# A change to a kernel

A Trainium2 kernel in Tile for eight cores. Each change is traced through the code before it is run; then its result is given, and at the end why.

## The inputs

From the reference program:

~~~python
D_MODEL = 1024
BATCH = 1
SEQ = 256
DEPTH = 2
N_A_LAYERS = DEPTH // 2
N_B_LAYERS = DEPTH - N_A_LAYERS
HGRN_EXPAND = 128
HGRN_HEADS = D_MODEL // HGRN_EXPAND
HGRN_DK = HGRN_EXPAND
HGRN_DV = D_MODEL // HGRN_HEADS
HGRN_D_KEY = HGRN_HEADS * HGRN_DK
HGRN_D_VAL = HGRN_HEADS * HGRN_DV
HGRN_CHUNK = 64
NSA_HEADS = 16
NSA_KV_HEADS = 4
NSA_GROUP = NSA_HEADS // NSA_KV_HEADS
NSA_HEAD_DIM = D_MODEL // NSA_HEADS
NSA_Q_WIDTH = NSA_HEADS * NSA_HEAD_DIM
N_BRANCH = 3
CMP_BLOCK = 32
CMP_STRIDE = 16
CMP_HIDDEN = 256
SEL_BLOCK = 64
N_SELECT = 16
WINDOW = 512
Q_BLOCK = 128
ROPE_THETA = 10000.0
FFN_HIDDEN = -(-8 * D_MODEL // (3 * 256)) * 256
EPS = 1e-6
NEG_INF = -1e30
FORCE_SCORE = 1e9
kernel_name = 'yoco_hgrn2_nsa_hybrid'
_drawn_inputs = setup_float32
def setup_float32(seed: int = 0) -> dict:
    key = jax.random.key(0)
    ks = jax.random.split(key, 24)
    D = D_MODEL
    def nrm(k, shape, scale):
        return jax.random.normal(k, shape, jnp.float32) * scale
    def gain(k, shape):
        return 1.0 + nrm(k, shape, 0.02)
    return {
        'x': nrm(ks[0], (BATCH, SEQ, D), 1.0),
        'c': nrm(ks[1], (BATCH, D), 1.0),
        'ada_w': nrm(ks[2], (2 * DEPTH, D, 3 * D), 0.5 * D ** -0.5),
        'ada_b': nrm(ks[3], (2 * DEPTH, 3 * D), 0.02),
        'norm_mix': gain(ks[4], (DEPTH, D)),
        'norm_ffn': gain(ks[5], (DEPTH, D)),
        'hgrn_w_in': nrm(ks[6], (N_A_LAYERS, D, 2 * HGRN_D_KEY + 2 * HGRN_D_VAL), D ** -0.5),
        'hgrn_lower_bounds': nrm(ks[7], (N_A_LAYERS, HGRN_D_KEY), 0.5),
        'hgrn_out_norm': gain(ks[8], (N_A_LAYERS, HGRN_DV)),
        'hgrn_w_out': nrm(ks[9], (N_A_LAYERS, HGRN_D_VAL, D), HGRN_D_VAL ** -0.5),
        'kv_ada_w': nrm(ks[10], (D, 2 * D), 0.5 * D ** -0.5),
        'kv_ada_b': nrm(ks[11], (2 * D,), 0.02),
        'kv_norm': gain(ks[12], (D,)),
        'nsa_w_kv': nrm(ks[13], (D, 2 * N_BRANCH * NSA_KV_HEADS * NSA_HEAD_DIM), D ** -0.5),
        'nsa_k_norm': gain(ks[14], (N_BRANCH, NSA_HEAD_DIM)),
        'cmp_pos': nrm(ks[15], (2, CMP_BLOCK, NSA_HEAD_DIM), 0.1),
        'cmp_w1': nrm(ks[16], (2, CMP_BLOCK * NSA_HEAD_DIM, CMP_HIDDEN), (CMP_BLOCK * NSA_HEAD_DIM) ** -0.5),
        'cmp_w2': nrm(ks[17], (2, CMP_HIDDEN, NSA_HEAD_DIM), CMP_HIDDEN ** -0.5),
        'nsa_w_q': nrm(ks[18], (N_B_LAYERS, D, NSA_Q_WIDTH + N_BRANCH * NSA_HEADS), D ** -0.5),
        'nsa_q_norm': gain(ks[19], (N_B_LAYERS, NSA_HEAD_DIM)),
        'nsa_w_out': nrm(ks[20], (N_B_LAYERS, NSA_Q_WIDTH, D), NSA_Q_WIDTH ** -0.5),
        'ffn_w_in': nrm(ks[21], (DEPTH, D, 2 * FFN_HIDDEN), D ** -0.5),
        'ffn_w_out': nrm(ks[22], (DEPTH, FFN_HIDDEN, D), FFN_HIDDEN ** -0.5),
    }
def setup_float32(seed=0):
    import zlib
    import numpy as np
    out = dict(_drawn_inputs(seed))
    spreads = {}
    factors = {'norm_mix': 8.0,
     'norm_ffn': 6.905,
     'hgrn_out_norm': 8.0,
     'kv_ada_b': 8.0,
     'kv_norm': 24.347,
     'nsa_k_norm': 23.483,
     'cmp_pos': 26.454,
     'nsa_q_norm': 23.612}
    for name, (base, spread) in spreads.items():
        noise = np.random.default_rng([zlib.crc32(name.encode()), seed]).standard_normal(out[name].shape)
        drawn = base * np.exp(spread * noise) if base else spread * noise
        out[name] = __import__('jax').numpy.asarray(drawn.astype(out[name].dtype))
    for name, factor in factors.items():
        out[name] = (out[name] * factor).astype(out[name].dtype)
    return out
def setup_inputs():
    return {k: jnp.asarray(v).astype(jnp.bfloat16) for k, v in setup_float32(0).items()}
~~~

## The kernel

This version passes the check below. Parts that the changes do not touch are left out, as marked.

~~~python
import numpy as np
from concourse import mybir
import concourse.bass as bass
F32 = mybir.dt.float32
F16 = mybir.dt.float16
BF = mybir.dt.bfloat16
AF = mybir.ActivationFunctionType
OP = mybir.AluOpType
AX = mybir.AxisListType
G8 = [list(range(8))]
EPS = 1e-6
NEG = -1e30
LE, SI = "natural_log_exp_and_others", "silu_and_others"
def input_shard_spec():
    c = ("core_a", "core_b", "hbm")
    return {
        "c": (None, c),
        "ada_w": (None, c, None),
        "kv_ada_w": (c, None),
        "hgrn_w_out": (None, None, c),
        "nsa_w_out": (None, None, c),
        "ffn_w_out": (None, c, None),
    }
def host_tables():
# ... lines 25 to 45 left out
    ident = np.eye(128, dtype=np.float32)
    bf = np.concatenate([lm.reshape(128, 384), cm.reshape(128, 64), tri, tri], axis=1).astype(ml_dtypes.bfloat16)
    f32 = np.concatenate([cos.reshape(128, 64), sin.reshape(128, 64), -sin.reshape(128, 64), valid], axis=1).astype(np.float32)
    return ident.astype(ml_dtypes.bfloat16), np.ascontiguousarray(bf), np.ascontiguousarray(f32)
def kernel(tc, ins, outs):
    nc = tc.nc
    E_ = mybir.EngineType
    tabs = [nc.inline_tensor(a, name=f"tab{i}") for i, a in enumerate(host_tables())]
    with tc.sbuf_pool(name="w", bufs=1) as wp, tc.sbuf_pool(name="s", bufs=1) as sp, tc.psum_pool(name="ps", bufs=1) as pp:
        with tc.manual_schedule(engines={E_.PE, E_.Activation, E_.DVE, E_.Pool, E_.SP}):
            spec = [("mr0", [128, 8, 16], F32), ("mr1", [128, 8, 32], F32), ("mr2", [128, 8, 32], F32), ("mr3", [128, 8, 32], F32)]
            spec += [(f"st{i}", [128, 8, 2], F32) for i in range(3)]
            spec += [(f"{n}{h}", [128, 8, 128], F16) for n in ("oG", "xG0", "rcv0", "xG1", "oH", "xG2", "rcv1") for h in "ab"]
            spec += [(f"outg{h}", [128, 8, 128], BF) for h in "ab"]
            dst = {n: sp.tile(shp, dt, name=n) for n, shp, dt in spec}
            with tc.collective(replica_groups=G8, shared_outs=[d[:] for d in dst.values()], sems=len(dst)) as cc:
                body(tc, nc, ins, outs, tabs, wp, sp, pp, cc, dst, dict(zip(dst, cc.sems)))
def body(tc, nc, ins, outs, tabs, wp, sp, pp, cc, dst, sems):
    V, S, PE, PO, SY = nc.vector, nc.scalar, nc.tensor, nc.gpsimd, nc.sync
    out = outs[0]
    def sb(shape, dt, name, tag=None):
        return sp.tile(shape, dt, name=name, tag=tag or name)
    def bank(i, shape, dt=F32):
        return pp.tile(shape, dt, name=f"bank{i}", tag=f"b{i}")
    def load(dst, src, after=None, eng=SY):
        i = eng.dma_start(out=dst, in_=src)
        if after is not None:
            tc.add_manual_dep(i.ins, after.ins.name, mybir.DependencyInfo(mybir.DependencyClass.Sync, mybir.DependencyReason.DATA), reason="load order")
        return i
# ... lines 75 to 77 left out
    ada2 = [wp.tile([128, 2, 3072], BF, name=f"ada{i}", tag=f"ada{i}") for i in range(2)]
# ... lines 79 to 91 left out
    hw = wp.tile([128, 8, 4, 128], BF, name="hw", tag="hw")
    hsrc = ins["hgrn_w_in"][0].rearrange("(k p) (q h c) -> p k q h c", p=128, q=4, h=8)
    def load_hw(q, k0, k1, after=None):
        load(hw[:, k0:k1, q], hsrc[:, k0:k1, q, bass.ds(pid, 1), :].rearrange("p k h c -> p k (h c)"), after=after)
# ... lines 96 to 106 left out
    A = sb([128, 3, 128], F16, "A")
# ... lines 108 to 111 left out
    PO.memset(pc[:], 0.0)
    vcz = sb([64, 128], F16, "vcz")
    PO.memset(vcz[:], 0.0)
    KKl = sb([128, 2, 288], F16, "KKl")
    PO.memset(KKl[:], 0.0)
    hcv = sb([128, 2, 64], F16, "hcv")
    PO.memset(hcv[:], 0.0)
    kcT = sb([128, 2, 16], F16, "kcT")
    PO.memset(kcT[:], 0.0)
    junk = [bank(7, [128, 512])]
    def W(n, c=512):
        for _ in range(n):
            PE.matmul(junk[0][:, 0:c], wsrc[:, 0:128], wsrc[:, 0:c], start=True, stop=True)
    def allgather(name, src, pat="R p f -> S p R f"):
        d = dst[name]
        n = cc.remote_dma_broadcast_einops(d[:], src[:], remote_sem=sems[name], repeat=pat)
        cc.wait_inc(sems[name], n, acquire=[d[:]])
        return d
    def gather2(name, src):
        return [allgather(name + "ab"[h], src[h]) for h in range(2)]
    def alltoall(name, src):
        d = dst[name]
        n = cc.remote_dma_broadcast_einops(d[:], src[:], remote_sem=sems[name], rearrange="R p S f -> S p R f")
        cc.wait_inc(sems[name], n, acquire=[d[:]])
        return d
# ... lines 137 to 149 left out
    def modpart(bk, cols):
        ps = bank(bk, [128, len(cols), 2])
        for i, (w, j) in enumerate(cols):
            PE.matmul(ps[:, i], w[:, j * 128:(j + 1) * 128], chl[:], start=True, stop=True)
        return ps
    ps0 = modpart(0, [(ada[0], j) for j in range(16)])
    mp0 = sb([128, 16], F32, "mp0")
    i_mp0 = V.tensor_reduce(mp0[:], ps0[:], axis=AX.X, op=OP.add)
    mr0 = allgather("mr0", mp0)
    PO.tensor_copy(id16[:], idb[:])
    W(3)
# ... lines 161 to 163 left out
    wkv = wp.tile([128, 8, 6, 64], BF, name="wkv")
    ksrc = ins["nsa_w_kv"].rearrange("(k p) (j h c) -> p k j h c", p=128, j=6, h=4)
    wq = wp.tile([128, 8, 128], BF, name="wq")
    wg48 = wp.tile([128, 8, 48], BF, name="wg48")
    def load_wkv(lo, hi, after=None):
        for s_, j in list(enumerate((2, 4, 0, 1, 3, 5)))[lo:hi]:
            load(wkv[:, :, s_], ksrc[:, :, j, bass.ds(pid // 2, 1), :].rearrange("p k h c -> p k (h c)"), after=after)
            after = None
    cw2 = wp.tile([128, 2, 2, 64], BF, name="cw2")
# ... lines 173 to 181 left out
    hwo = wp.tile([128, 8, 128], BF, name="hwo")
# ... lines 183 to 185 left out
    def load_fwi(l, ts=(0, 1), after=None):
        if len(fwi) == l:
            fwi.append(wp.tile([128, 8, 2, 352], BF, name=f"fwi{l}", tag="fwi0"))
        for t in ts:
            load(fwi[l][:, :, t], fsrc[l][:, :, t, bass.ds(pid, 1), :].rearrange("p k h m -> p k (h m)"), after=after)
    def load_fwo(l, after=None):
        wo = wp.tile([128, 3, 1024], BF, name=f"fwo{l}", tag="fwo0")
        load(wo[:, 0:2], ins["ffn_w_out"][l, 0:256].rearrange("(m p) d -> p m d", p=128), after=after)
        load(wo[0:96, 2], ins["ffn_w_out"][l, 256:352])
        fwo.append(wo)
    load_fwi(0)
    ss0 = sb([128, 2, 2], F32, "ss0")
    r0 = sb([128, 2], F32, "r0")
# ... lines 199 to 216 left out
    for k in range(8):
        for j in range(2):
            PE.matmul(psx[k // 2][:, k % 2, j * 128:(j + 1) * 128], xt[:, j, k * 128:(k + 1) * 128], dgx[:, j], start=True, stop=True)
    psv2 = bank(5, [128, 2, 128], BF)
    for j in range(2):
# ... lines 222 to 224 left out
    m0 = sb([128, 16], F32, "m0")
    V.tensor_reduce(m0[:], mr0[:].rearrange("p r c -> p c r"), axis=AX.X, op=OP.add)
    V.tensor_tensor(m0[:], m0[:], vT[:, 0:16], OP.add)
    gs0 = sb([128, 8], F32, "gs0")
# ... lines 229 to 236 left out
    def proj(bk, q):
        ps = bank(bk, [128, 256])
        for k in (0, 2, 1, 3, 4, 6, 5, 7):
            PE.matmul(ps[:], hw[:, k, q], hT[:, k], start=(k == 0), stop=(k == 7))
        return ps
    psf = proj(0, 1)
    psq = proj(6, 0)
# ... lines 244 to 258 left out
    N = Nx[:, 1:257]
    V.tensor_tensor_scan(N, ones2[:], spf[:], 0.0, OP.mult, OP.add)
    S.activation(cq[:], cq[:], AF.Exp, scale=-1.0)
    P = sb([128, 256], F32, "P")
# ... lines 263 to 267 left out
    X = sb([128, 8, 256], F16, "X", "D4")
    Dl = sb([128, 6, 256], F32, "Dl", "G6")
    spz = sb([128, 256], F32, "spz")
    def levels(eng, lo, hi):
        for l in range(lo, hi):
            b = (32, 16, 8, 4, 2, 1)[l]
            n = 128 // b
            gv = N.rearrange("p (n t b) -> p n t b", t=2, b=b)
            pv = P[:].rearrange("p (n t b) -> p n t b", t=2, b=b)
            dv = Dl[:, l].rearrange("p (n t b) -> p n t b", t=2, b=b)
            gm = gv[:, :, 0, b - 1:b].to_broadcast([128, n, b])
            eng.tensor_tensor(dv[:, :, 0], pv[:, :, 0], gm, OP.subtract)
            eng.tensor_tensor(dv[:, :, 1], gm, gv[:, :, 1], OP.subtract)
    def times_q(lo, hi):
        for l in range(lo, hi):
            b = 128 >> l
            xv = X[:, l].rearrange("p (n t b) -> p n t b", t=2, b=b)[:, :, 1]
            V.tensor_tensor(xv, xv, qb[:].rearrange("p (n t b) -> p n t b", t=2, b=b)[:, :, 1], OP.mult)
# ... lines 286 to 304 left out
    psD = bank(4, [128, 6, 2, 32])
    PE.matmul(psA[:, 0:128], X[:, 0, 0:128], X[:, 0, 128:256], start=True, stop=True)
    for j in range(2):
        PE.matmul(psA[0:64, 128 + j * 64:192 + j * 64], X[:, 1, j * 128:j * 128 + 64], X[:, 1, j * 128 + 64:j * 128 + 128], start=True, stop=True)
    W(3)
    for n in range(4):
        PE.matmul(psA[64 * (n % 2):64 * (n % 2) + 32, 256 + 32 * (n // 2):288 + 32 * (n // 2)], X[:, 2, n * 64:n * 64 + 32], X[:, 2, n * 64 + 32:n * 64 + 64], start=True, stop=True)
    for lv in (0, 1, 5, 2, 3, 4):
        for blk in range(8):
            j, i = blk // 4, blk % 4
            a, b = (X[:, 3 + lv], X[:, 3 + lv]) if lv < 5 else (kb[:], qb[:])
            PE.matmul(psD[32 * i:32 * i + 32, lv, j], a[:, blk * 32:blk * 32 + 32], b[:, blk * 32:blk * 32 + 32], start=True, stop=True)
    psm1 = modpart(2, [(ada[0], j) for j in range(16, 24)] + [(ada[1], j) for j in range(24)])
    vv = sb([128, 2, 128], F16, "vv")
# ... lines 319 to 330 left out
    with nc.allow_low_precision("sum of disjoint masked terms"):
        V.tensor_reduce(Ds[:].rearrange("p j t -> p (j t)"), Dm[:].rearrange("p l t -> p t l"), axis=AX.X, op=OP.add)
    for i in range(4):
        eng = V.tensor_copy if i % 2 else S.copy
        eng(A[32 * i:32 * i + 32, 0::2, 32 * i:32 * i + 32], Ds[32 * i:32 * i + 32])
    mp1 = sb([128, 32], F32, "mp1")
    i_mp1 = V.tensor_reduce(mp1[:], psm1[:], axis=AX.X, op=OP.add)
    mr1 = allgather("mr1", mp1)
    load_wkv(0, 1, i_mp1)
    S.activation(cg[:], cg[:], AF.Exp, scale=-1.0)
# ... lines 341 to 345 left out
    pso = bank(3, [128, 256])
    PE.matmul(pso[:, 0:128], vv[:, 0], A[:, 0], start=True, stop=True)
    PE.matmul(pso[:, 128:256], vv[:, 0], A[:, 1], start=True, stop=False)
    PE.matmul(pso[:, 128:256], vv[:, 1], A[:, 2], start=False, stop=True)
    sqo = sb([128, 256], BF, "sqo")
    og = sb([128, 256], F32, "og")
    rbo = sb([128, 256], F32, "rbo")
    oT = [sb([128, 128], F16, f"oT{h}") for h in range(2)]
    tk = [slice(0, 128), slice(128, 256)]
    psr = [bank((4, 6)[h], [128, 128]) for h in range(2)]
    for h in range(2):
        S.activation(sqo[:, tk[h]], pso[:, tk[h]], AF.Square)
        PE.matmul(psr[h][:], onesb, sqo[:, tk[h]], start=True, stop=True)
    V.tensor_tensor(og[:], pso[:], sgg[:], OP.mult)
    for h in range(2):
# ... lines 361 to 366 left out
    nwo = wp.tile([128, 8, 128], BF, name="nwo")
    nsrc = ins["nsa_w_out"][0].rearrange("(k p) c -> p k c", p=128)
    load(nwo[:, 0:4], nsrc[:, 0:4])
    md = sb([128, 112], F32, "md")
    V.tensor_reduce(md[:, 16:48], mr1[:].rearrange("p r c -> p c r"), axis=AX.X, op=OP.add)
    V.tensor_tensor(md[:, 16:48], md[:, 16:48], vT[:, 16:48], OP.add)
    gates = sb([128, 4], F32, "gates")
# ... lines 374 to 376 left out
    def scale_shift(i, sc, sh, gn):
        V.scalar_tensor_tensor(gsc[:, i], md[:, sc:sc + 8], 1.0, vT[:, gn:gn + 8], OP.add, OP.mult)
        V.tensor_copy(shc[:, i], md[:, sh:sh + 8])
# ... lines 380 to 382 left out
    def ffn_scaled(l, i, plan):
        if plan[0] is None:
            fws.append(wp.tile([128, 8, 704], F16, name=f"fws{l}", tag="ada0"))
        for k, eng in plan[1:]:
            src = fwi[l][:, k].rearrange("p t m -> p (t m)")
            if eng is S:
                S.activation(fws[l][:, k], src, AF.Copy, scale=gsc[:, i, k:k + 1])
            else:
                eng.tensor_scalar(fws[l][:, k], src, gsc[:, i, k:k + 1], None, OP.mult)
    fws = []
    ffn_scaled(0, 0, [None, (0, S), (1, V), (2, V), (3, V)])
    xh = [[sb([128, 128], F16, f"xh{i}{h}") for h in range(2)] for i in range(3)]
    toks = [slice(0, 128), slice(128, 256)]
    def new_x(ps, gi, xi, fill=None, between=None):
        gt = gates[:, gi:gi + 1]
        xg = []
        for h in range(2):
            if h == 1 and between is not None:
                between()
            V.scalar_tensor_tensor(xh[xi][h][:], ps[h][:], gt, xT[:, toks[h]] if xi == 0 else xh[xi - 1][h][:], OP.mult, OP.add)
            xg.append(allgather(f"xG{xi}" + "ab"[h], xh[xi][h]))
        sqh = sb([128, 256], BF, f"sqh{xi}", "sqh")
        pss = bank(6, [128, 2])
# ... lines 406 to 409 left out
        for h in range(2):
            PE.matmul(pss[:, h:h + 1], sqh[:, toks[h]], onesb[:, 0:1], start=True, stop=True)
        ssp = sb([128, 2], F32, f"ssp{xi}")
        i_s = S.copy(ssp[:], pss[:])
        st = allgather(f"st{xi}", ssp)
        if fill is not None:
            fill(1)
        return xg, st, (i_s if xi == 2 else i_)
    def rms(st, xi):
        r = sb([128, 2], F32, f"rx{xi}")
        V.tensor_reduce(r[:], st[:].rearrange("p r c -> p c r"), axis=AX.X, op=OP.add)
        S.activation(r[:], r[:], AF.Ln, scale=1.0 / 1024, bias=eps[:])
        S.activation(r[:], r[:], AF.Exp, scale=-0.5)
        return r
    def outproj(w, src, gi, xi, fill=None):
        ps = [bank((0, 1)[h], [128, 128]) for h in range(2)]
        for h in range(2):
            for k in range(8):
                PE.matmul(ps[h][:], w[:, k], src[h][:, k], start=(k == 0), stop=(k == 7))
        return new_x(ps, gi, xi, fill)
    bps = {}
    def ffn_bias(l, i, ms):
        if l not in bps:
            bps[l] = bank(2, [128, 3, 2, 64])
        for m in ms:
            M = 128 if m < 2 else 96
# ... lines 436 to 445 left out
    def fill0(part):
        if part == 0:
            ffn_scaled(0, 0, [1, (4, V), (5, V), (6, V), (7, V)])
            ffn_bias(0, 0, (0, 1))
            bc0.append(ffn_bias(0, 0, (2,)))
# ... lines 451 to 467 left out
    kvada = wp.tile([128, 2048], BF, name="kvada")
# ... lines 469 to 472 left out
    def ffn(l, xg, st, i, bc, mid):
# ... lines 474 to 482 left out
        for h in range(2):
            for m in range(3):
                M = 128 if m < 2 else 96
                ps = bank(3 * h + m, [128, 2, 128])
                for t in range(2):
                    for k in range(8):
                        PE.matmul(ps[0:M, t], fws[l][:, k, t * 352 + m * 128:t * 352 + m * 128 + M], xg[h][:, k], start=(k == 0), stop=(k == 7))
                pab[h, m] = ps
                if h == 0 and m == 2:
                    PE.matmul(prb[:], onesb, dg[:].rearrange("p a b -> p (a b)"), start=True, stop=True)
                    S.copy(rb[:], prb[:])
        for h in range(2):
            def last(m, M):
                V.scalar_tensor_tensor(u[h][0:M, m], t2s[m][0:M], bc[0:M, m, 1:2], t1s[m][0:M], OP.add, OP.mult)
            t1s, t2s = [], []
            for m in range(3):
                M = 128 if m < 2 else 96
# ... lines 500 to 512 left out
        for h in range(2):
            pay = sb([128, 8, 128], F16, f"pay{l}{h}", f"F{h}")
            pss = [bank(b_, [128, 4, 128]) for b_ in ((0, 1), (2, 3))[h]]
            for g in range(2):
                for c in range(4):
                    for m in range(2):
                        PE.matmul(pss[g][:, c], fwo[l][:, m, (4 * g + c) * 128:(4 * g + c + 1) * 128], u[h][:, m], start=(c == 0 and m == 0), stop=False)
            for g in range(2):
                for c in range(4):
                    PE.matmul(pss[g][:, c], fwo[l][0:96, 2, (4 * g + c) * 128:(4 * g + c + 1) * 128], u[h][0:96, 2], start=False, stop=(c == 3))
                eng = V.tensor_copy if g else S.copy
                i_ = eng(pay[:, 4 * g:4 * g + 4], pss[g][:])
# ... lines 525 to 530 left out
    for v, n in ((0, 2), (2, 1), (3, 1)):
        g = gq[:] if v < 2 else gk[:, v - 1]
        shp = [128, 2, n, 32]
        for h in range(2):
            sl, ot = slice(32 * h, 32 * h + 32), slice(32 - 32 * h, 64 - 32 * h)
            for o_, tt, gs in ((rc, t_cos, sl), (rs, t_nsin if h == 0 else t_sin, ot)):
                PO.tensor_tensor(o_[:, :, v:v + n, sl], tt.unsqueeze(2).to_broadcast(shp), g[:, gs].unsqueeze(1).unsqueeze(1).to_broadcast(shp), OP.mult)
    gkq = sb([16, 64], F32, "gkq")
    PO.tensor_tensor(gkq[:], gk[0:16, 0], gq[0:16], OP.mult)
    def mid0():
        psv3 = bank(6, [128, 64], BF)
        PE.transpose(psv3[:, 0:56], vec2[:], idb[0:56, 0:56])
        S.copy(vT[:, 128:184], psv3[:, 0:56])
        for a in range(2):
            PO.tensor_copy(vb[:, a], vT[:, (48, 128)[a]:(48, 128)[a] + 16])
            PO.tensor_copy(vg[:, a], vT[:, (104, 144)[a]:(104, 144)[a] + 8])
        PO.tensor_copy(posb[:].rearrange("p a b -> p (a b)"), vT[:, 152:184])
# ... lines 548 to 550 left out
    rcv = ffn(0, xg0, st0, 0, bc0[0], mid0)
    ps = modpart(6, [(ada[2], j) for j in range(16)] + [(kvada[:], j) for j in range(16)])
    W(1)
    S.preload_act_table_set(LE)
    mp2 = sb([128, 32], F32, "mp2")
    i_mp2 = V.tensor_reduce(mp2[:], ps[:], axis=AX.X, op=OP.add)
    mr2 = allgather("mr2", mp2)
    load(wg48[:], ins["nsa_w_q"][0].rearrange("(k p) c -> p k c", p=128)[:, :, 1024:1072], after=i_mp2)
    for a in range(2):
        PO.tensor_copy(KKl[:].rearrange("p v (n s) -> p v n s", s=16)[:, :, 17 * a, 0::2], posb[:, :, 8 * a:8 * a + 8])
    wS = wp.tile([128, 8, 512], F16, name="wS", tag="hw")
    wgS = wp.tile([128, 8, 6], F16, name="wgS")
# ... lines 563 to 568 left out
    md2 = sb([128, 2, 16], F32, "md2")
    xg, st1, i_x2 = new_x(ps2, 1, 1, None, lambda: V.tensor_reduce(md2[:].rearrange("p a b -> p (a b)"), mr2[:].rearrange("p r c -> p c r"), axis=AX.X, op=OP.add))
    V.tensor_tensor(md2[:], md2[:], vb[:], OP.add)
    V.scalar_tensor_tensor(gsc[:, 1:3], md2[:, :, 8:16], 1.0, vg[:], OP.add, OP.mult)
    V.tensor_copy(shc[:, 1:3], md2[:, :, 0:8])
    cw1 = wp.tile([128, 2, 16, 256], BF, name="cw1")
    load_wkv(5, 6, i_x2)
    after = None
    for v in range(2):
        load(cw1[:, v], ins["cmp_w1"][v].rearrange("(j p) h -> p j h", p=128), after=after)
        after = None
# ... lines 580 to 582 left out
    load(ada2[1][:, 1], ins["ada_w"][3])
    load_fwi(1, (0,))
    brow = sb([128, 518], F32, "brow")
    for k in range(8):
# ... lines 587 to 593 left out
    wg = wp.tile([128, 8, 3, 2], BF, name="wg")
# ... lines 595 to 598 left out
    for k in range(6):
        PO.tensor_scalar(wS[:, k, 384:512], wkv[:, k, 4:6].rearrange("p a b -> p (a b)"), gsc[:, 2, k:k + 1], None, OP.mult)
    psb = bank(1, [128, 256])
    def bias_mm(o, i, w):
        for k in range(8):
            PE.matmul(o, shc[:, i, k:k + 1].to_broadcast([128, 128]), w(k), start=(k == 0), stop=(k == 7))
    bias_mm(psb[:, 0:128], 1, lambda k: wq[:, k])
    bias_mm(psb[:, 128:256], 2, lambda k: wkv[:, k, 0:2].rearrange("p a b -> p (a b)"))
    S.copy(brow[:, 0:256], psb[:])
    pst = [bank((4, 2)[j], [128, 256]) for j in range(2)]
    r1 = rms(st1, 1)
    for k in range(8):
        src = wkv[:, k, 2:4].rearrange("p a b -> p (a b)")
        if k == 7:
            continue
        if k > 4:
            S.activation(wS[:, k, 256:384], src, AF.Copy, scale=gsc[:, 2, k:k + 1])
        else:
            V.tensor_scalar(wS[:, k, 256:384], src, gsc[:, 2, k:k + 1], None, OP.mult)
    for j in range(2):
        for k in range(8):
            PE.matmul(pst[j][:], xg[j][:, k], wS[:, k, 0:256], start=(k == 0), stop=(k == 7))
    PT = sb([128, 2, 4, 64], F16, "PT", "G6")
    KV = sb([128, 2, 2, 64], F16, "KV")
    vw = sb([128, 2, 2, 64], F16, "vw")
    gl = sb([128, 2, 6], F32, "gl")
    sqk = sb([128, 2, 4, 64], F32, "sqk", "F4")
    rn = sb([128, 2, 4], F32, "rn")
    rn16 = sb([128, 2, 4], F16, "rn16")
    pn = sb([128, 2, 4, 64], F16, "pn")
    ra = sb([128, 2, 4, 64], F16, "ra")
    rbb = sb([128, 2, 4, 64], F16, "rbb")
    qr = sb([128, 2, 2, 64], F16, "qr")
    kr = sb([128, 2, 2, 2, 64], F16, "kr")
    f2 = lambda a: a.rearrange("p v d -> p (v d)")
    def pt_qk(j):
        V.scalar_tensor_tensor(f2(PT[:, j]), pst[j][:, 0:256], r1[:, j:j + 1], brow[:, 0:256], OP.mult, OP.add)
        S.activation(f2(sqk[:, j]), f2(PT[:, j]), AF.Square)
    psB = bank(6, [128, 3, 134])
    pvv = []
    def proj_b():
        bias_mm(psB[:, 2, 0:128], 2, lambda k: wkv[:, k, 2:4].rearrange("p a b -> p (a b)"))
        bias_mm(psB[:, 2, 128:134], 1, lambda k: wg[:, k].rearrange("p a b -> p (a b)"))
        for j in range(2):
            for k in range(8):
                PE.matmul(psB[:, j, 0:128], xg[j][:, k], wS[:, k, 256:384], start=(k == 0), stop=(k == 7))
            for k in range(8):
                PE.matmul(psB[:, j, 128:134], xg[j][:, k], wgS[:, k], start=(k == 0), stop=(k == 7))
    def pt_kv():
        for j in range(2):
            V.scalar_tensor_tensor(f2(KV[:, j]), psB[:, j, 0:128], r1[:, j:j + 1], brow[:, 256:384], OP.mult, OP.add)
    def pt_g():
        for j in range(2):
            V.scalar_tensor_tensor(gl[:, j], psB[:, j, 128:134], r1[:, j:j + 1], brow[:, 384:390], OP.mult, OP.add)
        PO.tensor_scalar(ge[:].rearrange("p j b h -> p j (b h)"), gl[:], -1.0, 40.0, OP.mult, OP.min)
        S.activation(ge[:], ge[:], AF.Exp)
        PO.tensor_scalar(ge[:], ge[:], 1.0, None, OP.add)
    def proj_v(part):
        if part == 2:
            pvv.append(bank(5, [128, 3, 128]))
            bias_mm(pvv[0][:, 2], 2, lambda k: wkv[:, k, 4:6].rearrange("p a b -> p (a b)"))
        else:
            for k in range(8):
                PE.matmul(pvv[0][:, part], xg[part][:, k], wS[:, k, 384:512], start=(k == 0), stop=(k == 7))
    def pt_vw():
        ps = pvv[0]
        for j in range(2):
            V.scalar_tensor_tensor(f2(vw[:, j]), ps[:, j], r1[:, j:j + 1], brow[:, 390:518], OP.mult, OP.add)
    def red(j):
        V.tensor_reduce(rn[:, j], sqk[:, j], axis=AX.X, op=OP.add)
    def ln_exp(j):
        S.activation(rn[:, j], rn[:, j], AF.Ln, scale=1.0 / 64, bias=eps[:])
        S.activation(rn16[:, j], rn[:, j], AF.Exp, scale=-0.5)
    def p_n(j):
        V.tensor_tensor(pn[:, j], PT[:, j], rn16[:, j].unsqueeze(2).to_broadcast([128, 4, 64]), OP.mult)
    def rope(j, step):
        dup = lambda a: a.unsqueeze(2).to_broadcast([128, 2, 2, 64])
        if step == 0:
            (PO if j else V).tensor_tensor(ra[:, j], pn[:, j], rc[:, j], OP.mult)
        elif step == 1:
            V.tensor_tensor(rbb[:, j, :, 0:32], pn[:, j, :, 32:64], rs[:, j, :, 0:32], OP.mult)
        elif step == 2:
            V.tensor_tensor(rbb[:, j, :, 32:64], pn[:, j, :, 0:32], rs[:, j, :, 32:64], OP.mult)
        elif step == 3:
            V.tensor_tensor(qr[:, j], ra[:, j, 0:2], rbb[:, j, 0:2], OP.add)
        else:
            V.tensor_tensor(kr[:, j], dup(ra[:, j, 2:4]), dup(rbb[:, j, 2:4]), OP.add)
    ptc = [bank((3, 4)[v], [128, 256], F16) for v in range(2)]
    ptr = [bank(1, [128, 4, 128], F16)]
    qkT = [sb([128, 4, 128], F16, f"qkT{j}") for j in range(2)]
    def tr_c(j):
        for v in range(2):
            for l in range(2):
                PE.transpose(ptc[v][64 * l:64 * l + 64, j * 128:(j + 1) * 128], KV[:, j, v], id16[:])
    def tr_qk(j):
        if j:
            ptr.append(bank(7, [128, 4, 128], F16))
        PE.transpose(ptr[j][:, 3], f2(pn[:, j, 0:2]), id16[:])
        if j == 0:
            proj_v(2)
        PE.transpose(ptr[j][:, 0], f2(qr[:, j]), id16[:])
        for b in range(2):
            PE.transpose(ptr[j][:, 1 + b], kr[:, j, b].rearrange("p a b -> p (a b)"), id16[:])
    mx = sb([128, 2, 2, 2], F32, "mx")
    nmx = sb([128, 2, 2, 2], F32, "nmx")
    den = sb([128, 2, 2, 2], F32, "den")
    p0 = sb([128, 2, 2, 128], F16, "p0")
    p1 = sb([128, 2, 2, 256], F16, "p1")
    psS = {}
    def scores(j, hs_=(0, 1)):
        n = 128 * (j + 1)
        for h in hs_:
            ps = bank((0, 1, 2, 4)[2 * j + h], [128, 2, n])
            psS[j, h] = ps
            hs = slice(64 * h, 64 * h + 64)
            for b in range(2):
                for jk in range(j + 1):
                    PE.matmul(ps[:, b, jk * 128:(jk + 1) * 128], qkT[j][hs, 0], qkT[jk][hs, 1 + b], start=(b == 0 and jk == 0), stop=False)
            PE.matmul(ps[:, :, j * 128:(j + 1) * 128], idb[:], t_tri2, start=False, stop=True)
    def maxes(j, h, b=slice(0, 2), fill=lambda: None):
        V.tensor_reduce(mx[:, j, h, b], psS[j, h][:, b], axis=AX.X, op=OP.max)
        fill()
        V.tensor_scalar(nmx[:, j, h, b], mx[:, j, h, b], -0.125, None, OP.mult)
    def exps(j, hs_=(0, 1), bs=(0, 1)):
        for h in hs_:
            for b in bs:
                S.activation((p0, p1)[j][:, h, b], psS[j, h][:, b], AF.Exp, scale=0.125, bias=nmx[:, j, h, b:b + 1], accum_out=den[:, j, h, b:b + 1])
    def compress(psc, v):
        kv_ = KKl[:, v].rearrange("p (n s) -> p n s", s=16)
        for a in range(2):
            for j in range(16):
                rhs, o = (kv_[:, 0:16, 2 * j], psc[:, v, a, 0:16]) if j < 8 else (kv_[:, 2:18, 2 * j - 16], psc[:, v, a, 1:17])
                PE.matmul(o, cw1[:, v, j, a * 128:(a + 1) * 128], rhs, start=False, stop=(v == 1 and a == 1 and j == 15))
    ge = sb([128, 2, 3, 2], F32, "ge")
    proj_b()
    pt_qk(0)
    for k in range(6, 8):
        S.activation(wS[:, k, 384:512], wkv[:, k, 4:6].rearrange("p a b -> p (a b)"), AF.Copy, scale=gsc[:, 2, k:k + 1])
    red(0)
    ln_exp(0)
    pt_qk(1)
    p_n(0)
    red(1)
    ln_exp(1)
    for step in range(5):
        rope(0, step)
    tr_qk(0)
    S.copy(brow[:, 256:390], psB[:, 2])
    S.copy(brow[:, 390:518], pvv[0][:, 2])
    S.copy(qkT[0][:], ptr[0][:])
    pt_kv()
    W(1)
    tr_c(0)
    tr_c(1)
    p_n(1)
    rope(1, 0)
    for v, cp in ((0, S.copy), (1, V.tensor_copy)):
        cp(KKl[0:64, v, 16:272], ptc[v][0:64])
        cp(KKl[64:128, v, 16:271], ptc[v][64:128, 1:256])
    scores(0)
    pt_g()
    maxes(0, 0, fill=lambda: rope(1, 1))
    exps(0, (0,))
    rope(1, 2)
    maxes(0, 1, fill=lambda: rope(1, 3))
    rope(1, 4)
    psc = bank(3, [128, 2, 2, 17])
    PE.matmul(psc[:].rearrange("p v a c -> p (v a c)"), id16[:], pc[:].rearrange("p a b c -> p (a b c)")[:, 0:68], start=True, stop=False)
    compress(psc, 0)
    compress(psc, 1)
    tr_qk(1)
    exps(0, (1,))
    S.copy(qkT[1][:], ptr[1][:])
    proj_v(0)
    scores(1)
    gval = sb([128, 2, 2], F32, "gval")
    posh = sb([128, 4], F32, "posh")
    zc = sb([128, 4, 15], F32, "zc")
    ec = sb([128, 4, 15], F32, "ec")
    hc = sb([128, 2, 15], F16, "hc")
    coef = sb([128, 2, 2, 2], F32, "coef")
    dgc = sb([128, 8, 128], F16, "dgc")
    pT0 = sb([128, 2, 2, 128], F16, "pT0")
    pT1 = [sb([128, 2, 2, 128], F16, f"pT1{h}") for h in range(2)]
    def weigh(j, h, b, eng):
        eng.tensor_scalar(dgc[:, 4 * j + 2 * h + b], id16[:], coef[:, j, b, h:h + 1], None, OP.mult)
    psc4 = psc[:].rearrange("p v a c -> p (v a) c")
    V.tensor_reduce(posh[:], psc4[:, :, 0::16], axis=AX.X, op=OP.add)
    V.tensor_tensor(zc[:], psc4[:, :, 1:16], posh[:].unsqueeze(2).to_broadcast([128, 4, 15]), OP.add)
    V.tensor_scalar(ec[:], zc[:], -1.0, 40.0, OP.mult, OP.min)
    V.tensor_tensor(coef[:, 0], ge[:, 0, 1:3], den[:, 0].rearrange("p h b -> p b h"), OP.mult)
    V.reciprocal(gval[:], ge[:, :, 0])
    V.reciprocal(coef[:, 0], coef[:, 0])
    for h in range(2):
        for b in range(2):
            weigh(0, h, b, PO)
    PO.tensor_tensor(gval[:], gval[:], t_valid.unsqueeze(2).to_broadcast([128, 2, 2]), OP.mult)
    S.activation(ec[:], ec[:], AF.Exp)
    S.activation(ec[:], ec[:], AF.Ln, bias=1.0)
    S.activation(ec[:], ec[:], AF.Exp, scale=-1.0)
    maxes(1, 0, slice(0, 1), lambda: V.tensor_tensor(hc[:], zc[:, 0:2], ec[:, 0:2], OP.mult))
    exps(1, (0,), (0,))
    dup = lambda a: a.unsqueeze(2).to_broadcast([128, 2, 2, 15])
    V.tensor_tensor(hcv[:].rearrange("p a (d c) -> p a d c", d=2)[:, :, :, 0:15], dup(zc[:, 2:4]), dup(ec[:, 2:4]), OP.mult)
    maxes(1, 0, slice(1, 2))
    psc2 = bank(3, [128, 128])
    for a in range(2):
        PE.matmul(psc2[0:15, 0:64], hc[:, a], cw2[:, 0, a], start=(a == 0), stop=(a == 1))
    for a in range(2):
        PE.matmul(psc2[0:64, 64:128], hcv[:, a], cw2[:, 1, a], start=(a == 0), stop=(a == 1))
    ps = modpart(7, [(ada[2], j) for j in range(16, 24)] + [(ada[3], j) for j in range(24)])
    junk[0] = bank(7, [128, 512])
    kss = sb([16, 1], F32, "kss")
    kcj = sb([16, 64], F32, "kcj")
    kdg = sb([16, 16], F16, "kdg")
    kc = sb([16, 2, 64], F16, "kc")
    S.activation(kcj[0:15], psc2[0:15, 0:64], AF.Square, accum_out=kss[0:15])
    S.activation(kss[0:15], kss[0:15], AF.Ln, scale=1.0 / 64, bias=eps[0:15])
    S.activation(kss[0:15], kss[0:15], AF.Exp, scale=-0.5)
    S.activation(kdg[0:15, 0:15], id16[0:15, 0:15], AF.Copy, scale=kss[0:15])
    d2 = lambda a: a.unsqueeze(1).to_broadcast([15, 2, 64])
    V.tensor_tensor(kc[0:15], d2(psc2[0:15, 0:64]), d2(gkq[0:15]), OP.mult)
    exps(1, (0,), (1,))
    pb0 = bank(0, [128, 2, 2, 128])
    for h in range(2):
        for b in range(2):
            PE.matmul(pb0[:, h, b], p0[:, h, b], dgc[:, 2 * h + b], start=True, stop=True)
    pkc = bank(6, [128, 16])
    PE.matmul(pkc[:, 0:15], kc[0:15].rearrange("p a b -> p (a b)"), kdg[0:15, 0:15], start=True, stop=True)
    mp3 = sb([128, 32], F32, "mp3")
    i_mp3 = V.tensor_reduce(mp3[:], ps[:], axis=AX.X, op=OP.add)
    mr3 = allgather("mr3", mp3)
    load_fwi(1, (1,), i_mp3)
    maxes(1, 1)
    exps(1, (1,))
    V.tensor_copy(vcz[0:15, 0:64], psc2[0:15, 64:128])
    V.tensor_copy(vcz[32:47, 64:128], psc2[32:47, 64:128])
    def coef1(h, rec):
        if rec:
            V.reciprocal(coef[:, 1, :, h], coef[:, 1, :, h])
        else:
            V.tensor_tensor(coef[:, 1, :, h], ge[:, 1, 1:3, h], den[:, 1, h], OP.mult)
    coef1(0, False)
    coef1(0, True)
    PO.tensor_tensor(md4[:], mr3[:, 0:4], mr3[:, 4:8], OP.add)
    PO.tensor_tensor(md4[:, 0:2], md4[:, 0:2], md4[:, 2:4], OP.add)
    PO.tensor_tensor(md4[:, 0], md4[:, 0], vT[:, 64:96], OP.add)
    PO.tensor_tensor(md[:, 64:96], md4[:, 0], md4[:, 1], OP.add)
    PO.tensor_tensor(gsc[:, 3], md[:, 80:88], vT[:, 120:128], OP.mult)
    PO.tensor_tensor(gsc[:, 3], gsc[:, 3], vT[:, 120:128], OP.add)
    PO.tensor_copy(shc[:, 3], md[:, 72:80])
    PO.tensor_copy(gates[:, 2:3], md[:, bass.ds(ppid + 64, 1)])
    PO.tensor_copy(gates[:, 3:4], md[:, bass.ds(ppid + 88, 1)])
    for h in range(2):
        V.tensor_copy(kcT[64 * h:64 * h + 64, h, 0:15], pkc[64 * h:64 * h + 64, 0:15])
    weigh(1, 0, 0, V)
    weigh(1, 0, 1, V)
    psC = bank(3, [128, 64])
    PE.matmul(psC[:], idb[:], t_cm, start=True, stop=False)
    for j in range(2):
        PE.matmul(psC[:, 32 * j:32 * j + 32], qkT[j][:, 3], kcT[:].rearrange("p a b -> p (a b)"), start=False, stop=(j == 1))
    proj_v(1)
    sc_ = sb([128, 4, 16], F32, "sc_")
    cmx = sb([128, 4], F32, "cmx")
    psC4 = psC[:].rearrange("p (a b) -> p a b", a=4)
    V.tensor_reduce(cmx[:], psC4, axis=AX.X, op=OP.max)
    coef1(1, False)
    V.tensor_tensor(sc_[:], psC4, cmx[:].unsqueeze(2).to_broadcast([128, 4, 16]), OP.subtract)
    coef1(1, True)
    S.activation(sc_[:], sc_[:], AF.Exp, scale=0.125)
    weigh(1, 1, 0, V)
    weigh(1, 1, 1, V)
    cden = sb([128, 2, 2], F32, "cden")
    V.tensor_reduce(cden[:].rearrange("p j h -> p (j h)"), sc_[:], axis=AX.X, op=OP.add)
    scg = sb([128, 4, 16], F32, "scg")
    V.tensor_tensor(scg[:], sc_[:], gval[:].rearrange("p j h -> p (j h)").unsqueeze(2).to_broadcast([128, 4, 16]), OP.mult)
    V.reciprocal(cden[:], cden[:])
    V.tensor_tensor(pc[:, :, :, 0:16], scg[:].rearrange("p (j h) c -> p j h c", j=2), cden[:].unsqueeze(3).to_broadcast([128, 2, 2, 16]), OP.mult)
    pt_vw()
    S.copy(pT0[:], pb0[:])
    pb1 = [bank((1, 2)[h], [128, 2, 2, 128]) for h in range(2)]
    def pb1_(h):
        for b in range(2):
            for jk in range(2):
                PE.matmul(pb1[h][:, b, jk], p1[:, h, b, jk * 128:(jk + 1) * 128], dgc[:, 4 + 2 * h + b], start=True, stop=True)
    pb1_(0)
    pb1_(1)
    S.copy(pT1[0][:], pb1[0][:])
    pTc = sb([64, 2, 128], F16, "pTc")
    pbc = bank(3, [128, 2, 128], F16)
    for j in range(2):
        PE.transpose(pbc[0:64, j], pc[:, j].rearrange("p a b -> p (a b)"), id16[:])
    S.copy(pTc[:], pbc[0:64])
    V.tensor_copy(pT1[1][:], pb1[1][:])
    psoo = [bank((0, 4)[j], [128, 128]) for j in range(2)]
    oT2 = [sb([128, 128], F16, f"oU{j}") for j in range(2)]
    for j in range(2):
        for h in range(2):
            for b in range(2):
                for jk in range(j + 1):
                    PE.matmul(psoo[j][64 * h:64 * h + 64], vw[:, jk, b], pT0[:, h, b] if j == 0 else pT1[h][:, b, jk], start=(b == 0 and jk == 0), stop=False)
        PE.matmul(psoo[j][:], vcz[:], pTc[:, j], start=False, stop=True)
        S.copy(oT2[j][:], psoo[j][:])
    oG2 = gather2("oH", oT2)
    ffn_scaled(1, 3, [None] + [(k, S if k == 3 else PO if k == 7 else V) for k in range(8)])
    ffn_bias(1, 3, (0,))
    bc1 = []
    def fill1(part):
        if part == 0:
            bc1.append(ffn_bias(1, 3, (1, 2)))
    xg, st2, i_x3 = outproj(nwo, oG2, 2, 2, fill1)
    load_fwo(1, i_x3)
    dgt = sb([128, 128], F16, "dgt")
    V.tensor_scalar(dgt[:], id16[:], gates[:, 3:4], None, OP.mult)
    rcv = ffn(1, xg, st2, 3, bc1[0], None)
    pf = [bank(4 + j, [128, 128]) for j in range(2)]
    W(3)
    for j in range(2):
        PE.matmul(pf[j][:], xh[2][j][:], id16[:], start=True, stop=False)
        for k in range(8):
            PE.matmul(pf[j][:], rcv[j][:, k], dgt[:], start=False, stop=(k == 7))
        fin = sb([128, 128], BF, f"fin{j}")
        V.tensor_copy(fin[:], pf[j][:])
        og_ = allgather("outg" + "ab"[j], fin)
        SY.dma_start(out=out[0, j * 128:(j + 1) * 128], in_=og_[:].rearrange("p r c -> p (r c)"))
~~~

## The check

Each version is built for the chip and then run in the instruction-level simulator with its race detector on. The run must end, and the outputs must be finite and agree with the reference within bounds. A version can fail by a data race, a semaphore race, a deadlock, NaN or inf, wrong values, a read of memory that it has not written, or a refusal by the build. The simulator fills memory that was never written with NaN and refuses most reads of bytes that still belong to an earlier tile. Tile gives a tile its slot at its first write; tiles of one tag take their slots in the order in which the code first writes them, while other ready work may be reordered; a deadlock over slots is found when the kernel is built.

## Change 1, to the kernel above

~~~diff
--- before.py
+++ after.py
@@ -796,11 +796,10 @@
     S.activation(ec[:], ec[:], AF.Exp)
     S.activation(ec[:], ec[:], AF.Ln, bias=1.0)
     S.activation(ec[:], ec[:], AF.Exp, scale=-1.0)
-    maxes(1, 0, slice(0, 1), lambda: V.tensor_tensor(hc[:], zc[:, 0:2], ec[:, 0:2], OP.mult))
-    exps(1, (0,), (0,))
+    V.tensor_tensor(hc[:], zc[:, 0:2], ec[:, 0:2], OP.mult)
     dup = lambda a: a.unsqueeze(2).to_broadcast([128, 2, 2, 15])
     V.tensor_tensor(hcv[:].rearrange("p a (d c) -> p a d c", d=2)[:, :, :, 0:15], dup(zc[:, 2:4]), dup(ec[:, 2:4]), OP.mult)
-    maxes(1, 0, slice(1, 2))
+    maxes(1, 0)
     psc2 = bank(3, [128, 128])
     for a in range(2):
         PE.matmul(psc2[0:15, 0:64], hc[:, a], cw2[:, 0, a], start=(a == 0), stop=(a == 1))
@@ -818,19 +817,21 @@
     S.activation(kdg[0:15, 0:15], id16[0:15, 0:15], AF.Copy, scale=kss[0:15])
     d2 = lambda a: a.unsqueeze(1).to_broadcast([15, 2, 64])
     V.tensor_tensor(kc[0:15], d2(psc2[0:15, 0:64]), d2(gkq[0:15]), OP.mult)
-    exps(1, (0,), (1,))
+    exps(1, (0,))
+    pkc = bank(6, [128, 16])
+    PE.matmul(pkc[:, 0:15], kc[0:15].rearrange("p a b -> p (a b)"), kdg[0:15, 0:15], start=True, stop=True)
+    maxes(1, 1)
+    mp3 = sb([128, 32], F32, "mp3")
+    i_mp3 = V.tensor_reduce(mp3[:], ps[:], axis=AX.X, op=OP.add)
+    mr3 = allgather("mr3", mp3)
+    load_fwi(1, (1,), i_mp3)
+    for h in range(2):
+        V.tensor_copy(kcT[64 * h:64 * h + 64, h, 0:15], pkc[64 * h:64 * h + 64, 0:15])
+    exps(1, (1,), (0,))
     pb0 = bank(0, [128, 2, 2, 128])
     for h in range(2):
         for b in range(2):
             PE.matmul(pb0[:, h, b], p0[:, h, b], dgc[:, 2 * h + b], start=True, stop=True)
-    pkc = bank(6, [128, 16])
-    PE.matmul(pkc[:, 0:15], kc[0:15].rearrange("p a b -> p (a b)"), kdg[0:15, 0:15], start=True, stop=True)
-    mp3 = sb([128, 32], F32, "mp3")
-    i_mp3 = V.tensor_reduce(mp3[:], ps[:], axis=AX.X, op=OP.add)
-    mr3 = allgather("mr3", mp3)
-    load_fwi(1, (1,), i_mp3)
-    maxes(1, 1)
-    exps(1, (1,))
     V.tensor_copy(vcz[0:15, 0:64], psc2[0:15, 64:128])
     V.tensor_copy(vcz[32:47, 64:128], psc2[32:47, 64:128])
     def coef1(h, rec):
@@ -849,8 +850,6 @@
     PO.tensor_copy(shc[:, 3], md[:, 72:80])
     PO.tensor_copy(gates[:, 2:3], md[:, bass.ds(ppid + 64, 1)])
     PO.tensor_copy(gates[:, 3:4], md[:, bass.ds(ppid + 88, 1)])
-    for h in range(2):
-        V.tensor_copy(kcT[64 * h:64 * h + 64, h, 0:15], pkc[64 * h:64 * h + 64, 0:15])
     weigh(1, 0, 0, V)
     weigh(1, 0, 1, V)
     psC = bank(3, [128, 64])
@@ -866,6 +865,7 @@
     V.tensor_tensor(sc_[:], psC4, cmx[:].unsqueeze(2).to_broadcast([128, 4, 16]), OP.subtract)
     coef1(1, True)
     S.activation(sc_[:], sc_[:], AF.Exp, scale=0.125)
+    exps(1, (1,), (1,))
     weigh(1, 1, 0, V)
     weigh(1, 1, 1, V)
     cden = sb([128, 2, 2], F32, "cden")
~~~

### Trace

1. Hunks in order.
 - Hunk 1: `maxes(1, 0, slice(0, 1), ...)`, the early `exps(1, (0,), (0,))` and `maxes(1, 0, slice(1, 2))` become a bare `hc` multiply and one `maxes(1, 0)`. Touches mx, nmx, hc, PSUM bank 2.
 - Hunk 2: `exps(1, (0,))` does both b. pkc (bank 6), `maxes(1, 1)`, the mp3 reduce and gather, load_fwi and the kcT copies come next; then `exps(1, (1,), (0,))`, then pb0 (bank 0).
 - Hunk 3: the old kcT copies go.
 - Hunk 4: `exps(1, (1,), (1,))` is placed after `S.activation(sc_[:], sc_[:], AF.Exp, scale=0.125)`. Touches p1[:, 1, 1], den[:, 1, 1, 1], bank 4.

2. Hunk 1: does `hc` still have its inputs? zc is written by the posh add, and ec by the third ScalarE activation just above. `maxes(1, 0)` uses the default b = slice(0, 2) and an empty fill: it reduces psS[1, 0], [128, 2, 256] in bank 2, to mx[:, 1, 0, 0:2], then writes nmx for both. scores(1) wrote that bank earlier. VectorE takes one PSUM input, which is legal. Closed by the `stop=True` matmul in scores.

3. Hunk 2, group h = 0: `exps(1, (0,))` runs b = 0, 1; it reads nmx[:, 1, 0, b], both written in step 2, and writes den[:, 1, 0, 0] and den[:, 1, 0, 1]. The next reader of these is `coef1(0, False)`, which follows. All of den[:, 1, 0] is there.

4. pkc: is bank 6 free? Its previous tile is psB, last read by `pt_g`, well before. The matmul reads kc from VectorE and kdg from ScalarE, both issued above it. pb0 in bank 0 replaces psS[0, 0], whose readers, `maxes(0, 0, ...)` and `exps(0, (0,))`, are earlier. Moving pb0 after pkc puts PE's order as psc2, modpart, pkc, pb0. dgc[0:4] comes from GpSimd earlier. No wait goes backwards.

5. Could the kcT copies now block VectorE in a cycle? They wait for the pkc matmul, which waits for kc (earlier on VectorE) and kdg (earlier on ScalarE). ScalarE's `exps(1, (0,))` waits only for `maxes(1, 0)`. `maxes(1, 1)` needs scores(1). Nothing waits on a later instruction of its own queue. kcT still precedes its reader `qkT[j][:, 3], kcT[:]...`; the memset of kcT is far above. No deadlock here.

6. mp3 reads `ps`, the bank 7 modpart tile, before any later junk write. `mr3` keeps its place before the md4 adds, and load_fwi still follows i_mp3.

7. h = 1: `maxes(1, 1)` writes nmx[:, 1, 1, 0:2]. `exps(1, (1,), (0,))` writes p1[:, 1, 0] and, through `accum_out=den[:, j, h, b:b + 1]`, only den[:, 1, 1, 0]. Who reads den[:, 1, 1, 1], and where? In program order after cmx:
 - `V.tensor_reduce(cmx[:], ...)`
 - `coef1(1, False)`: `V.tensor_tensor(coef[:, 1, :, h], ge[:, 1, 1:3, h], den[:, 1, h], OP.mult)` with h = 1, so it reads den[:, 1, 1], both b = 0 and b = 1.
 - sc_ subtract, `coef1(1, True)`: reciprocal of coef[:, 1, :, 1].
 - the sc_ Exp, and only then `exps(1, (1,), (1,))`, writing den[:, 1, 1, 1].
The read stands before the write in the code.

8. Does any earlier write cover that element? den is `sb([128, 2, 2, 2], F32, "den")`, under a tag of its own, with no memset. Its writers are exps(0, ...) to den[:, 0], and exps(1, ...) to [1, 0, 0], [1, 0, 1] and [1, 1, 0]. None touches [1, 1, 1]. Dependencies follow program order, so the later ScalarE write is held as a write after the read; it cannot be moved in front. The multiply therefore reads four unwritten bytes per partition, on every schedule.

9. Consequence: the fill value is NaN, so coef[:, 1, 1, 1] would be NaN, then `weigh(1, 1, 1, V)`, dgc[7] and pb1[1] would carry it into the attention output. The read itself comes first.

10. Remaining: p1[:, 1, 1] and bank 4. `pb1_(1)` reads p1 after the last exps. psoo[1] takes bank 4 after that exps has read psS[1, 1]. Both are in order.

11. Forecast: the certain fault is `coef1(1, False)` reading den[:, 1, 1, 1] before its only writer; no race or deadlock was found ahead of it. The failure is met as a read of never-written memory, with NaN as its symptom should that be what is reported.

Verdict before the run: it reads memory that it has not written, or goes out of bounds (chance of passing: 3 in 100).

### Result

The version read memory that it had not written, or went out of bounds.

~~~text
concourse.bass_interp.WorkerFailure: Worker process crashed during simulation: 1 (exit code 1), 2 (exit code 1), 3 (exit code 1), 4 (exit code 1), 5 (exit code 1), 6 (exit code 1), 7 (exit code 1), 8 (exit code 1)
Worker 1 raised RuntimeError: Attempt to read data for sbuf tensor den_1124 (id: 165) accessed memory that's partially uninitialized
(The other workers' errors are in this exception's `raised`, and on stderr.)
~~~

## Trying a fix

Step 7 found this fault: tensor den_1124 in Worker 1's message is `den`, and the partly uninitialized read is `coef1(1, False)` on den[:, 1, 1, 1]. A repair must put that multiply and its reciprocal after `exps(1, (1,), (1,))`, which keeps the deferred exponential.

~~~diff
--- before.py
+++ after.py
@@ -862,9 +862,9 @@
     psC4 = psC[:].rearrange("p (a b) -> p a b", a=4)
     V.tensor_reduce(cmx[:], psC4, axis=AX.X, op=OP.max)
-    coef1(1, False)
     V.tensor_tensor(sc_[:], psC4, cmx[:].unsqueeze(2).to_broadcast([128, 4, 16]), OP.subtract)
-    coef1(1, True)
     S.activation(sc_[:], sc_[:], AF.Exp, scale=0.125)
     exps(1, (1,), (1,))
+    coef1(1, False)
+    coef1(1, True)
     weigh(1, 1, 0, V)
     weigh(1, 1, 1, V)
~~~

Both elements of den[:, 1, 1] are now written before the multiply, and both `weigh(1, 1, ...)` calls still follow the reciprocal. VectorE waits for the last exponential, which needs only the earlier `maxes(1, 1)` and, through queue order, the sc_ subtract, so no cycle arises. The remaining risk is a second fault hidden by the early stop, in the moved PSUM work or in left-out lines; none is visible. Chance of passing: 93 in 100.

The patched version passed the check.

The run confirms that the moved `coef1` pair cures the uninitialized read and that no second fault lay behind it in the simulator; the patched version was not run on a chip. The last `exps` call stays deferred. The cden reduction, which needs only `sc_`, already stood behind the pair and both `weigh` calls on VectorE; the patch adds that the pair, and so the reduction behind it, waits for that last exponential. Placing all four calls after the reduction would also serve.

## Why change 1 failed

The rule that decides the case is that a VectorE multiply like this one may not read memory never written; it comes from the check and the message. Tile keeps program order between accesses to the same bytes, so a write placed after a read cannot supply it. In the passing kernel a single `exps(1, (1,))` ahead of `coef1` protected the read.

On a chip (not run) the multiply would take leftover SBUF bytes, and `coef[:, 1, 1, 1]` would weight one head and branch wrongly in the attention output.

The trace in hindsight. The forecast was right. Steps 7 and 8 decided it and hold: first the program order of the read and its write, then the absence of any other writer. The first result settles that the read itself is what is reported, not a NaN downstream. That run stopped too early to test everything in steps 4 to 6 and 10. The patched version ran to the end and passed with the moved PSUM work in place, so it bears out their finding of no deadlock and no bank fault. No step rested on left-out lines.

To carry over. When a call that writes a buffer slice by slice, through `accum_out` or otherwise, is split and one part moved later, list every reader of the moved slices, readers of larger ranges included, and check that each slice is written before the first instruction that reads it.
